# A change to a kernel

A Trainium2 kernel in Tile. Each change is traced through the code before it is run; then its result is given, and at the end why.

## The inputs

From the reference program:

~~~python
D_MODEL = 1024
BATCH = 1
SEQ = 256
DEPTH = 4
HEAD_DIM = 64
N_HEADS = D_MODEL // HEAD_DIM
SWA_KV_HEADS = max(1, N_HEADS // 8)
N_MIXERS = 3
SB_BLOCK = 128
MOBA_BLOCK = 256
MOBA_TOPK = 3
MOBA_QCHUNK = 16
SWA_WINDOW = 128
ROPE_THETA = 10000.0
D_FF = -(-8 * D_MODEL // (3 * 256)) * 256
EPS = 1e-6
kernel_name = "hybrid_sb_moba_swa_adaln_trunk"
_drawn_inputs = setup_inputs
def setup_inputs(seed: int = 0) -> dict:
    key = jax.random.key(seed)
    ks = jax.random.split(key, 20)
    d = D_MODEL
    hd = N_HEADS * HEAD_DIM
    n_sb, n_moba, n_swa = (DEPTH + 2) // 3, (DEPTH + 1) // 3, DEPTH // 3
    def nrm(k, shape, scale):
        return jax.random.normal(k, shape, jnp.float32) * scale
    return {
        "x": nrm(ks[0], (BATCH, SEQ, d), 1.0),
        "c": nrm(ks[1], (BATCH, d), 1.0),
        "ada_w": nrm(ks[2], (DEPTH, d, 6 * d), 0.5 * d ** -0.5),
        "ada_b": nrm(ks[3], (DEPTH, 6 * d), 0.02),
        "norm_gain": 1.0 + nrm(ks[4], (DEPTH, 2, d), 0.02),
        "ffn_w_gate": nrm(ks[5], (DEPTH, d, D_FF), d ** -0.5),
        "ffn_w_up": nrm(ks[6], (DEPTH, d, D_FF), d ** -0.5),
        "ffn_w_down": nrm(ks[7], (DEPTH, D_FF, d), D_FF ** -0.5),
        "sb_w_in": nrm(ks[8], (n_sb, d, 3 * hd), d ** -0.5),
        "sb_w_out": nrm(ks[9], (n_sb, hd, d), hd ** -0.5),
        "moba_w_in": nrm(ks[10], (n_moba, d, 3 * hd), d ** -0.5),
        "moba_qk_gain": 1.0 + nrm(ks[11], (n_moba, 2, HEAD_DIM), 0.02),
        "moba_w_out": nrm(ks[12], (n_moba, hd, d), hd ** -0.5),
        "swa_w_in": nrm(ks[13], (n_swa, d, (N_HEADS + 2 * SWA_KV_HEADS) * HEAD_DIM), d ** -0.5),
        "swa_qk_gain": 1.0 + nrm(ks[14], (n_swa, 2, HEAD_DIM), 0.02),
        "swa_sinks": nrm(ks[15], (n_swa, N_HEADS), 0.5),
        "swa_w_out": nrm(ks[16], (n_swa, hd, d), hd ** -0.5),
    }
def setup_inputs(seed=0):
    import zlib
    import numpy as np
    out = dict(_drawn_inputs(seed))
    spreads = {}
    factors = {'norm_gain': 4.028, 'moba_qk_gain': 8.0, 'swa_qk_gain': 8.0, 'swa_sinks': 200.0}
    for name, (base, spread) in spreads.items():
        noise = np.random.default_rng([zlib.crc32(name.encode()), seed]).standard_normal(out[name].shape)
        drawn = base * np.exp(spread * noise) if base else spread * noise
        out[name] = __import__('jax').numpy.asarray(drawn.astype(out[name].dtype))
    for name, factor in factors.items():
        out[name] = (out[name] * factor).astype(out[name].dtype)
    return out
~~~

## The kernel

This version passes the check below. Lines that stand in the diff are not repeated here, as marked.

~~~python
from contextlib import ExitStack
import numpy as np
import concourse.bass as bass
import concourse.tile as tile
from concourse import mybir
from concourse._compat import with_exitstack
F32 = mybir.dt.float32
F32R = mybir.dt.float32r
BF16 = mybir.dt.bfloat16
AF = mybir.ActivationFunctionType
ALU = mybir.AluOpType
AX = mybir.AxisListType
PSUM = bass.MemoryType.PSUM
P = 128
D = 1024
S = 256
KT = D // P
DEPTH = 4
NH = 16
HD = 64
DFF = 2816
FT = DFF // P
EPS = 1e-6
CH = 2048
NEG = -1.0e30
QK_SCALE = HD ** -0.5
LOG_EXP = "natural_log_exp_and_others"
SILU = "silu_and_others"
MIX = [i % 3 for i in range(DEPTH)]
MOD_ORDER = (
    [(c, k) for k in range(KT) for c in (1, 0)]
    + [(2, k) for k in range(KT)]
# ... lines 33 to 42 stand in the diff
    rawp = sb("raw", 5)
    hip = sb("whi", 3)
    lop = sb("wlo", 3)
    xpool = sb("x", 1)
    hpool = sb("h", 1)
    apool = sb("act", 22)
    opool = sb("tmp", 2)
    small = sb("small", 2)
    pp = ctx.enter_context(tc.tile_pool(name="ps", bufs=1, space=PSUM))
    PBUFS = {"pj": 1, "wo": 2, "z": 2, "at": 2, "o": 1}
    def ptile(tag):
        return pp.tile([P, 512], F32, tag=tag, name=f"ps_{tag}", bufs=PBUFS[tag])
    def atile(dt, name):
        return apool.tile([P, 512], dt, tag="act", name=name)
    total_w = sum(n_chunks(MIX[l]) for l in range(depth))
# ... lines 58 to 88 stand in the diff
            t = rawp.tile([P, CH], F32, tag="raw", name="raw")
            src = wst[e[1]] if e[0] == "w" else ada[e[1] * N_ADA + e[2]]
            nc.sync.dma_start(t, src)
            raws[state["dma"]] = t
            state["dma"] += 1
    def mod_at(l, c, k):
        i = MOD_ORDER.index((c, k))
        if not (l == 0 and i < 2 * KT):
            i = MOD_ORDER.index((c, KT - 1))
        prep(a_event[(l, i // 2)])
        return mod_col(l, c, k)
    def mod_col(l, c, k):
        return mods[l][:, c * KT + k : c * KT + k + 1]
    def ada_chunk(l, i, raw):
        if l not in mods:
            mods[l] = small.tile([P, 48], F32, tag="mod", name="mod")
# ... lines 105 to 114 stand in the diff
        elif cks[1][1] == KT - 1:
            todo = [(c, 0, KT) for c in sorted({c for c, _ in cks})]
        else:
            todo = []
        for c, k, n in todo:
            sl = slice(c * KT + k, c * KT + k + n)
            bsl = slice(l * 48 + sl.start, l * 48 + sl.stop)
            nc.vector.tensor_add(m[:, sl], m[:, sl], adab_sb[:, bsl])
            if c in (1, 4):
                g0 = (l * 2 + (c == 4)) * KT + k
                nc.vector.scalar_tensor_tensor(
                    m[:, sl], m[:, sl], 1.0, gain_sb[:, g0 : g0 + n], ALU.add, ALU.mult
                )
    def prep(n):
        n = min(n, len(events) - 1)
        while state["prep"] <= n:
            i = state["prep"]
            issue(i)
            e, raw = events[i], raws.pop(i)
            if e[0] == "a":
                ada_chunk(e[1], e[2], raw)
            else:
                hi = hip.tile([P, CH], F32R, tag="hi", name="hi")
                lo = lop.tile([P, CH], F32R, tag="lo", name="lo")
# ... lines 139 to 184 stand in the diff
            follow(u, tables["load"])
        tables["users"] = []
    def uses_table(ins):
        if tables["load"] is not None:
            follow(tables["load"], ins)
        tables["users"].append(ins)
        return ins
    acc = {}
    def sumsq(k):
        sq = opool.tile([P, S], F32, tag="sq", name="sq")
        nc.scalar.activation(sq, xT[k], AF.Square)
        if k == 0:
            acc["t"] = sq
        elif k < KT - 1:
            a = opool.tile([P, S], F32, tag="sqa", name="sqa")
            nc.vector.tensor_add(a, acc["t"], sq)
            acc["t"] = a
        if k == KT - 2:
            acc["p"] = ptile("at")
            nc.tensor.matmul(acc["p"][:, :S], mean_w, acc["t"], start=True, stop=False)
        if k == KT - 1:
            nc.tensor.matmul(acc["p"][:, :S], mean_w, sq, start=False, stop=True)
    def norm(l, sub):
        c_scale, c_shift = (1, 0) if sub == 0 else (4, 3)
        rstd = opool.tile([P, S], F32, tag="rstd", name="rstd")
        if sub == 0:
            table_set(LOG_EXP)
        uses_table(nc.scalar.activation(rstd, acc["p"][:, :S], AF.Ln, bias=eps_t))
        uses_table(nc.scalar.activation(rstd, rstd, AF.Exp, scale=-0.5))
        if sub == 1:
            table_set(SILU)
        hh, hl = [], []
        for k in range(KT):
            t = opool.tile([P, S], F32, tag="ht", name="ht")
# ... lines 219 to 230 stand in the diff
        nc.tensor.matmul(ps, whi, alo, start=False, stop=False, skip_group_check=True)
        nc.tensor.matmul(ps, wlo, ahi, start=False, stop=stop, skip_group_check=True)
    def tt3(ps, hhi, hlo, whi, wlo, start, stop):
        nc.tensor.matmul(ps, hhi, whi, start=start, stop=False, skip_group_check=True)
        nc.tensor.matmul(ps, hhi, wlo, start=False, stop=False, skip_group_check=True)
        nc.tensor.matmul(ps, hlo, whi, start=False, stop=stop, skip_group_check=True)
# ... lines 237 to 244 stand in the diff
                k = 2 * c + kk
                for j in range(2):
                    tok = slice(j * P, (j + 1) * P)
                    for n in range(2):
# ... lines 249 to 263 stand in the diff
        v = [[None, None], [None, None]]
        for j in range(2):
            for n in range(2):
                v[j][n] = atile(F32, "v")
                nc.scalar.copy(v[j][n], ps[j][n])
        return v
# ... lines 270 to 276 stand in the diff
            a = a_tiles[hh_]
            pt = ptile("at")
            for b in range(3):
# ... lines 280 to 292 stand in the diff
            rows = slice(hh_ * HD, (hh_ + 1) * HD)
            at = ats[hh_]
            nc.tensor.matmul(po[rows, 0:S], vf(1, h), at[:, P : 3 * P], start=True, stop=False, skip_group_check=True)
            nc.tensor.matmul(po[rows, 0:P], vf(0, h), at[:, 0:P], start=False, stop=True, skip_group_check=True)
        if pair % 2 == 0:
            oT["hi", pair // 2] = atile(F32R, "oth")
            oT["lo", pair // 2] = atile(F32R, "otl")
        cols = slice((pair % 2) * S, (pair % 2 + 1) * S)
        hi, lo = oT["hi", pair // 2][:, cols], oT["lo", pair // 2][:, cols]
        nc.scalar.copy(hi, po[:, :S])
        nc.vector.tensor_sub(lo, po[:, :S], hi.bitcast(F32))
    def o_of(part, k):
        return oT[part, k // 2][:, (k % 2) * S : (k % 2 + 1) * S]
    def out_proj_part(wbase, banks, ks, chunks):
        for k in ks:
            for c in chunks:
                whi, wlo = need(wbase + c)
                for j in range(2):
                    cols = slice(k * S + j * P, k * S + (j + 1) * P)
                    reg = banks[c][:, j * S : (j + 1) * S]
                    mm3(reg, whi[:, cols], wlo[:, cols], o_of("hi", k), o_of("lo", k), k == 0 and j == 0, k == KT - 1)
    def out_proj(l, wbase, last_step):
        banks = {0: ptile("wo"), 1: ptile("wo")}
        out_proj_part(wbase, banks, range(KT - 1), (0, 1))
        last_step()
        out_proj_part(wbase, banks, (KT - 1,), (0, 1))
        for c in (0, 1):
            for j in range(2):
                residual(l, 2, 2 * c + j, banks[c][:, j * S : (j + 1) * S])
        for c in (2, 3):
            bank = ptile("wo")
            whi, wlo = need(wbase + c)
            for j in range(2):
                for k in range(KT):
# ... lines 327 to 361 stand in the diff
                nc.scalar.activation(e, e, AF.Exp, scale=-1.0)
# ... lines 363 to 383 stand in the diff
        nc.sync.dma_start(gt, qkg[which].unsqueeze(0).to_broadcast([P, 2, HD]))
        rc = opool.tile([P, 2, 2, HD], F32, tag="ropec", name="ropec", bufs=1)
        nc.sync.dma_start(rc, ropec)
        tab = opool.tile([P, 2, 2, 2, HD], F32, tag="ropet", name="ropet", bufs=1)
        hf = HD // 2
        for qk in range(2):
            g = gt[:, qk, :]
            for j in range(2):
                nc.vector.tensor_mul(tab[:, j, qk, 0, :], rc[:, j, 0, :], g)
                nc.vector.tensor_mul(tab[:, j, qk, 1, 0:hf], rc[:, j, 1, 0:hf], g[:, hf:HD])
                nc.vector.tensor_mul(tab[:, j, qk, 1, hf:HD], rc[:, j, 1, hf:HD], g[:, 0:hf])
        return tab
    def rope(src, n, tab, j, qk, rstd):
        hf = HD // 2
        s3 = src.rearrange("p (h d) -> p h d", d=HD)
        sq = opool.tile([P, 512], F32, tag="rsq", name="rsq")
        sq3 = sq[:, : n * HD].rearrange("p (h d) -> p h d", d=HD)
        nc.scalar.activation(sq[:, : n * HD], src, AF.Square)
        ss = small.tile([P, 8], F32, tag="ss", name="ss")
        nc.vector.tensor_reduce(ss[:, :n], sq3, AX.X, ALU.add)
        y = atile(F32, "roped")
        y3 = y[:, : n * HD].rearrange("p (h d) -> p h d", d=HD)
        cos = tab[:, j, qk, 0, :].unsqueeze(1).to_broadcast([P, n, HD])
        nc.vector.tensor_mul(y3, s3, cos)
        for f in range(2):
            a, b = slice(f * hf, (f + 1) * hf), slice((1 - f) * hf, (2 - f) * hf)
            sn = tab[:, j, qk, 1, a].unsqueeze(1).to_broadcast([P, n, hf])
            nc.vector.tensor_mul(sq3[:, :, a], s3[:, :, b], sn)
        nc.vector.tensor_add(y3, y3, sq3)
        t = small.tile([P, 8], F32, tag="rst", name="rst")
        nc.vector.tensor_scalar(ss[:, :n], ss[:, :n], 1.0 / HD, EPS, ALU.mult, ALU.add)
        nc.scalar.activation(t[:, :n], ss[:, :n], AF.Ln)
        nc.scalar.activation(t[:, :n], t[:, :n], AF.Exp, scale=-0.5)
        u = small.tile([P, 8], F32, tag="rsu", name="rsu")
        nc.vector.tensor_mul(u[:, :n], ss[:, :n], t[:, :n])
        nc.vector.scalar_tensor_tensor(u[:, :n], u[:, :n], -0.5, t[:, :n], ALU.mult, ALU.mult)
        nc.vector.scalar_tensor_tensor(rstd, u[:, :n], 1.5, t[:, :n], ALU.add, ALU.mult)
        return y
    def softmax(p, q, kk, rows_k, qscale, mask, sink):
        tiles = []
        for hd in range(2):
# ... lines 425 to 431 stand in the diff
            sc = qscale[:, :, h]
            nb = small.tile([P, 2], F32, tag="nb", name="nb")
            es = None
            if sink is None:
                nc.vector.scalar_tensor_tensor(nb, mx, -1.0, sc, ALU.mult, ALU.mult)
            else:
                nc.vector.tensor_mul(mx, mx, sc)
                nc.vector.tensor_scalar(nb, mx, sink[:, h : h + 1], -1.0, ALU.max, ALU.mult)
                es = small.tile([P, 2], F32, tag="es", name="es")
                nc.scalar.activation(es, nb, AF.Exp, bias=sink[:, h : h + 1])
            a = opool.tile([P, 384], F32, tag="a", name="a", bufs=4)
            sm = small.tile([P, 2], F32, tag="sm", name="sm")
            nc.scalar.activation(a[:, 0:S], z[:, 0:S], AF.Exp, scale=sc[:, 0:1], bias=nb[:, 0:1], accum_out=sm[:, 0:1])
            nc.scalar.activation(a[:, S : S + P], z[:, S : S + P], AF.Exp, scale=sc[:, 1:2], bias=nb[:, 1:2], accum_out=sm[:, 1:2])
            if es is not None:
                nc.vector.tensor_add(sm, sm, es)
            nc.vector.reciprocal(sm, sm)
            nc.vector.tensor_scalar_mul(a[:, 0:S], a[:, 0:S], sm[:, 0:1])
            nc.vector.tensor_scalar_mul(a[:, S : S + P], a[:, S : S + P], sm[:, 1:2])
            tiles.append(a)
        return tiles
    def transposed(srcs):
        pt = ptile("at")
        for i, s in enumerate(srcs):
            nc.tensor.transpose(pt[:, i * P : (i + 1) * P], s, ident)
# ... lines 457 to 516 stand in the diff
            nc.scalar.copy(vt[:, j * P : (j + 1) * P], pkv[j][:, P:S])
            r = small.tile([P, 8], F32, tag="rk", name="rk")
            y = rope(pkv[j][:, 0:P], 2, tab, j, 1, r[:, 0:2])
            y3 = y[:, 0:P].rearrange("p (h d) -> p h d", d=HD)
            d = atile(F32, "kdup")
            d4 = d[:, 0:S].rearrange("p (h c d) -> p h c d", h=2, d=HD)
            for c in range(2):
                nc.vector.tensor_mul(d4[:, :, c, :], y3, r[:, 0:2].unsqueeze(2).to_broadcast([P, 2, HD]))
# ... lines 525 to 541 stand in the diff
            finish(p - 1)
        out_proj(l, wbase + 5, lambda: finish(7))
    def ffn(l, wbase, hh, hl):
        ahi = [atile(F32R, "ahi") for _ in range(FT // 2)]
        alo = [atile(F32R, "alo") for _ in range(FT // 2)]
        tags = ["pj", "z", "z", "at"]
        def evac(f, ps):
            cols = slice((f % 2) * S, (f % 2 + 1) * S)
            hi, lo = ahi[f // 2][:, cols], alo[f // 2][:, cols]
            s = opool.tile([P, S], F32, tag="silu", name="silu")
            uses_table(nc.scalar.activation(s, ps[:, 0:S], AF.Silu))
            nc.vector.tensor_mul(s, s, ps[:, S : 2 * S])
            nc.scalar.copy(hi, s)
            nc.vector.tensor_sub(lo, s, hi.bitcast(F32))
        banks = [ptile(tags[0]), ptile(tags[1])]
        ws = [need(wbase), need(wbase + 1, 1)]
        for k in range(KT):
            for c in range(2):
                for j in range(2):
                    cols = slice(k * S + j * P, k * S + (j + 1) * P)
                    mm3(banks[c][:, j * S : (j + 1) * S], ws[c][0][:, cols], ws[c][1][:, cols], hh[k], hl[k], k == 0 and j == 0, k == KT - 1)
        for c in range(2):
            evac(c, banks[c])
        for f in range(2, FT):
            whi, wlo = need(wbase + f)
            ps = ptile(tags[f % 4])
            for j in range(2):
                for k in range(KT):
                    cols = slice(k * S + j * P, k * S + (j + 1) * P)
                    mm3(ps[:, j * S : (j + 1) * S], whi[:, cols], wlo[:, cols], hh[k], hl[k], k == 0, k == KT - 1)
            evac(f, ps)
        for dt in range(KT):
            ps = ptile("wo")
            for k in range(FT):
                i = dt * FT + k
                whi, wlo = need(wbase + FT + i // 16)
                cols = slice((i % 16) * P, (i % 16 + 1) * P)
                half = slice((k % 2) * S, (k % 2 + 1) * S)
                mm3(ps[:, :S], whi[:, cols], wlo[:, cols], ahi[k // 2][:, half], alo[k // 2][:, half], k == 0, k == FT - 1)
            if l + 1 < depth:
                residual(l, 5, dt, ps[:, :S])
            else:
                nc.vector.scalar_tensor_tensor(xT[dt], ps[:, :S], mod_at(l, 5, dt), xT[dt], ALU.mult, ALU.add)
                nc.sync.dma_start(out[dt], xT[dt])
    for k in range(KT):
        sumsq(k)
    prep(3)
    wbase = 0
    for l in range(depth):
        hh, hl = norm(l, 0)
        (sb_layer, moba_layer, swa_layer)[MIX[l]](l, wbase, hh, hl)
        wbase += layer_w[l] - FT - FT // 2
        hh, hl = norm(l, 1)
        ffn(l, wbase, hh, hl)
        wbase += FT + FT // 2
def _k_major(w, ks):
    n = w.shape[1]
    t = w.reshape(-1, ks, P, n).transpose(0, 2, 1, 3)
    return t.reshape(t.shape[0], P, ks * n)
def _weights(inp, depth=DEPTH):
# ... lines 602 to 626 stand in the diff
        for f in range(FT):
            gu = np.concatenate([inp[n][l][:, f * P : (f + 1) * P] for n in ("ffn_w_gate", "ffn_w_up")], 1)
            out += list(_k_major(gu, KT))
        dn = inp["ffn_w_down"][l].reshape(FT, P, KT, P).transpose(2, 0, 1, 3).reshape(FT // 2, 16, P, P)
        out += list(dn.transpose(0, 2, 1, 3).reshape(FT // 2, P, CH))
    return np.ascontiguousarray(np.stack(out))
def _arrays(inp, depth=DEPTH):
    arr = {}
    arr["wst"] = _weights(inp, depth)
    aw = []
    for l in range(depth):
        tiles = inp["ada_w"][l].T.reshape(6, KT, P, D)
# ... lines 639 to 648 stand in the diff
    inv = f32(1.0) / (f32(10000.0) ** (np.arange(0, HD, 2, dtype=f32) / f32(HD)))
    ang = (np.arange(S, dtype=f32)[::-1, None] * inv[None, :]).astype(f32)
    cos, sin = np.cos(ang).astype(f32), np.sin(ang).astype(f32)
    tab = np.stack([np.concatenate([cos, cos], 1), np.concatenate([-sin, sin], 1)], 1)
# ... lines 653 to 667 stand in the diff
    arrays = _arrays({k: np.asarray(v) for k, v in inputs.items()})
    nc = bacc.Bacc("TRN2", target_bir_lowering=False, num_devices=1)
    args = [
        nc.dram_tensor(n, arrays[n].shape, mybir.dt.from_np(arrays[n].dtype), kind="ExternalInput").ap() for n in _NAMES
    ]
    args.append(nc.dram_tensor("out", (KT, P, S), F32, kind="ExternalOutput").ap())
    with tile.TileContext(nc) as tc:
        trunk(tc, *args)
    r = run_bass_kernel_spmd(nc, [arrays], core_ids=[0])
    got = r.results[0]["out"]
    return np.ascontiguousarray(got.reshape(D, S).T[::-1])[None]
~~~

## The check

Each version is built for the chip and then run in the instruction-level simulator with its race detector on. The run must end, and the outputs must be finite and agree with the reference within bounds. A version can fail by a data race, a semaphore race, a deadlock, NaN or inf, wrong values, a read of memory that it has not written, or a refusal by the build. The simulator fills memory that was never written with NaN and refuses most reads of bytes that still belong to an earlier tile. Tile gives a tile its slot at its first write; tiles of one tag take their slots in the order in which the code first writes them, while other ready work may be reordered; a deadlock over slots is found when the kernel is built.

## Change 1, to the kernel above

~~~diff
--- before.py
+++ after.py
@@ -33,10 +33,12 @@
     + [(c, k) for k in range(KT) for c in (4, 3)]
     + [(5, k) for k in range(KT)]
 )
+MIXER_ADA = {3: 20}
+FFN_ADA = [16, 16, 8, 0]
 def n_chunks(kind):
     return {0: 4 + 8 + 4, 1: 4 + 8 + 4, 2: 4 + 1 + 4}[kind] + FT + FT // 2
 @with_exitstack
-def trunk(ctx: ExitStack, tc, wst, ada, xin, cin, adab, gain, qkg, sinks, ropec, consts, scanreset, maskb, out, depth=DEPTH):
+def trunk(ctx: ExitStack, tc, wst, ada, xin, cin, small0, small1, masks, qkg, sinks, ropec, out, depth=DEPTH):
     nc = tc.nc
     sb = lambda name, bufs: ctx.enter_context(tc.tile_pool(name=name, bufs=bufs))
     cpool = sb("const", 1)
@@ -58,31 +60,39 @@
     layer_w = [n_chunks(MIX[l]) for l in range(depth)]
     N_ADA = len(MOD_ORDER) // 2
     events = []
+    queue = [("a", l, i) for l in range(depth) for i in range(N_ADA)]
     w = 0
     for l in range(depth):
-        queue = [("a", 0, i) for i in range(N_ADA)] if l == 0 else []
-        queue += [("a", l + 1, i) for i in range(N_ADA)] if l + 1 < depth else []
         n_att = layer_w[l] - FT - FT // 2
-        for i in range(layer_w[l]):
-            if l == 0 and i < 4:
-                take, before = 2, True
-            elif i < n_att:
-                take, before = (1 if l == 0 or i % 3 == 2 else 0), False
-            else:
-                take, before = -(-len(queue) // (layer_w[l] - i)), False
-            ads, queue = queue[:take], queue[take:]
-            events += ads + [("w", w)] if before else [("w", w)] + ads
-            w += 1
-        assert not queue
+        if l == 0:
+            for i in range(KT):
+                events += [queue.pop(0), ("w", w)]
+                w += 1
+        done = KT if l == 0 else 0
+        for slots, last in ((n_att - done, (l, MIXER_ADA.get(l, 20))), (FT + FT // 2, (l + 1, FFN_ADA[l]))):
+            n_ada = sum(e[1:] < last for e in queue)
+            for i in range(slots):
+                events.append(("w", w))
+                w += 1
+                for _ in range((i + 1) * n_ada // slots - i * n_ada // slots):
+                    events.append(queue.pop(0))
+    assert not queue
     w_event = {e[1]: n for n, e in enumerate(events) if e[0] == "w"}
     a_event = {(e[1], e[2]): n for n, e in enumerate(events) if e[0] == "a"}
     raws = {}
     split = {}
     mods = {}
-    state = {"dma": 0, "prep": 0}
+    state = {"dma": 0, "prep": 0, "after": {}}
     cact = cpool.tile([P, D], F32, name="cact")
-    adab_sb = cpool.tile([P, DEPTH * 48], F32, name="adab")
-    gain_sb = cpool.tile([P, DEPTH * 2 * KT], F32, name="gain")
+    def follow(a, b):
+        tc.add_manual_dep(
+            b.ins, a.ins.name,
+            mybir.DependencyInfo(mybir.DependencyClass.NoSync, mybir.DependencyReason.DATA),
+            reason="table set order",
+        )
+    def filler(engine, ins):
+        if engine in state["after"]:
+            follow(state["after"][engine], ins)
     def issue(n):
         while state["dma"] <= min(n, len(events) - 1):
             e = events[state["dma"]]
@@ -105,10 +115,10 @@
         m = mods[l]
         for j in range(2):
             c, k = MOD_ORDER[2 * i + j]
-            nc.vector.scalar_tensor_tensor(
+            filler("v", nc.vector.scalar_tensor_tensor(
                 raw[:, j * D : (j + 1) * D], raw[:, j * D : (j + 1) * D], 1.0, cact,
                 ALU.mult, ALU.mult, accum_out=mod_col(l, c, k),
-            )
+            ))
         cks = [MOD_ORDER[2 * i], MOD_ORDER[2 * i + 1]]
         if l == 0 and i < KT:
             todo = [(c, k, 1) for c, k in cks]
@@ -139,46 +149,39 @@
                 H = CH // 2
                 for j in range(2):
                     cols = slice(j * H, (j + 1) * H)
-                    nc.scalar.copy(hi[:, cols], raw[:, cols])
-                    nc.vector.tensor_sub(lo[:, cols], raw[:, cols], hi[:, cols].bitcast(F32))
+                    filler("s", nc.scalar.copy(hi[:, cols], raw[:, cols]))
+                    filler("v", nc.vector.tensor_sub(lo[:, cols], raw[:, cols], hi[:, cols].bitcast(F32)))
                 split[e[1]] = (hi, lo)
             state["prep"] += 1
             issue(i + 4)
     def need(wi, ahead=2):
         prep(w_event[min(wi + ahead, total_w - 1)])
         return split[wi]
-    issue(0)
     craw = rawp.tile([P, CH], F32, tag="raw", name="raw")
     nc.sync.dma_start(craw[:, :D], cin.to_broadcast([P, D]))
-    xT = []
-    for k in range(KT):
-        t = xpool.tile([P, S], F32, name=f"x{k}")
-        nc.sync.dma_start(t, xin[k])
-        xT.append(t)
-    nc.sync.dma_start(adab_sb, adab)
-    nc.sync.dma_start(gain_sb, gain)
-    con = cpool.tile([P, 3 * P], F32, name="con")
-    nc.sync.dma_start(con, consts)
-    ident, mean_w, strict_T = (con[:, i * P : (i + 1) * P] for i in range(3))
-    scan_reset_sb = cpool.tile([P, 384], F32, name="scanreset")
-    nc.sync.dma_start(scan_reset_sb, scanreset)
-    nc.sync.dma_start(craw[:, D : D + S], maskb)
+    early = cpool.tile([P, P + DEPTH * 64], F32, name="early")
+    nc.sync.dma_start(early, small0)
+    mean_w = early[:, 0:P]
+    adab_sb = early[:, P : P + DEPTH * 48]
+    gain_sb = early[:, P + DEPTH * 48 :]
+    xall = xpool.tile([P, KT * S], F32, name="x")
+    nc.sync.dma_start(xall, xin)
+    xT = [xall[:, k * S : (k + 1) * S] for k in range(KT)]
+    issue(2)
+    late = cpool.tile([P, P + 384], F32, name="late")
+    nc.sync.dma_start(late, small1)
+    ident, scan_reset = late[:, 0:P], late[:, P:]
+    nc.sync.dma_start(craw[:, D : D + 3 * P], masks)
     identb = cpool.tile([P, P], BF16, name="identb")
     nc.vector.tensor_copy(identb, ident)
-    window_b = cpool.tile([P, S], BF16, name="windowb")
-    nc.vector.tensor_copy(window_b, craw[:, D : D + S])
-    causal_b = window_b[:, 0:P]
+    mask_b = cpool.tile([P, 3 * P], BF16, name="maskb")
+    nc.vector.tensor_copy(mask_b, craw[:, D : D + 3 * P])
+    causal_b, window_b, strict_b = mask_b[:, 0:P], mask_b[:, 0 : 2 * P], mask_b[:, 2 * P :]
     eps_t = cpool.tile([P, 1], F32, name="eps")
     nc.vector.memset(eps_t, EPS)
     sink_sb = cpool.tile([P, NH], F32, name="sinks")
     nc.sync.dma_start(sink_sb, sinks.to_broadcast([P, NH]))
     tables = {"users": [nc.scalar.activation(cact, craw[:, :D], AF.Silu)], "load": None}
-    def follow(a, b):
-        tc.add_manual_dep(
-            b.ins, a.ins.name,
-            mybir.DependencyInfo(mybir.DependencyClass.NoSync, mybir.DependencyReason.DATA),
-            reason="table set order",
-        )
     def table_set(name):
         tables["load"] = nc.scalar.preload_act_table_set(name)
         for u in tables["users"]:
@@ -219,12 +222,14 @@
             nc.vector.scalar_tensor_tensor(t, xT[k], mod_at(l, c_scale, k), rstd, ALU.mult, ALU.mult)
             hi = hpool.tile([P, S], F32R, tag=f"hh{k}", name="hh")
             lo = hpool.tile([P, S], F32R, tag=f"hl{k}", name="hl")
-            nc.scalar.activation(hi, t, AF.Identity, bias=mod_at(l, c_shift, k))
-            nc.vector.scalar_tensor_tensor(
+            ins_hi = nc.scalar.activation(hi, t, AF.Identity, bias=mod_at(l, c_shift, k))
+            ins_lo = nc.vector.scalar_tensor_tensor(
                 lo, t, mod_at(l, c_shift, k), hi.bitcast(F32), ALU.add, ALU.subtract
             )
             hh.append(hi)
             hl.append(lo)
+            last = {"s": ins_hi, "v": ins_lo}
+        state["after"] = last
         return hh, hl
     def mm3(ps, whi, wlo, ahi, alo, start, stop):
         nc.tensor.matmul(ps, whi, ahi, start=start, stop=False, skip_group_check=True)
@@ -237,8 +242,8 @@
     def residual(l, c_gate, dt, ps):
         nc.vector.scalar_tensor_tensor(xT[dt], ps, mod_at(l, c_gate, dt), xT[dt], ALU.mult, ALU.add)
         sumsq(dt)
-    def wide_proj(wbase, hh, hl):
-        ps = [[ptile("pj"), ptile("wo")], [ptile("wo"), ptile("z")]]
+    def wide_proj(wbase, hh, hl, tags):
+        ps = [[ptile(tags[0]), ptile(tags[1])], [ptile(tags[2]), ptile(tags[3])]]
         for c in range(4):
             whi, wlo = need(wbase + c)
             for kk in range(2):
@@ -249,15 +254,15 @@
                         cols = slice(kk * D + n * 512, kk * D + (n + 1) * 512)
                         tt3(ps[j][n], hh[k][:, tok], hl[k][:, tok], whi[:, cols], wlo[:, cols], k == 0, k == KT - 1)
         return ps
-    def half_proj(wbase, hh, hl):
-        ps = [ptile("wo"), ptile("wo")]
+    def half_proj(wbase, hh, hl, tags):
+        ps = [ptile(tags[0]), ptile(tags[1])]
         for c in range(2):
             whi, wlo = need(wbase + c)
-            for kk in range(4):
-                k = 4 * c + kk
-                cols = slice(kk * 512, (kk + 1) * 512)
-                for j in range(2):
-                    tok = slice(j * P, (j + 1) * P)
+            for j in range(2):
+                tok = slice(j * P, (j + 1) * P)
+                for kk in range(4):
+                    k = 4 * c + kk
+                    cols = slice(kk * 512, (kk + 1) * 512)
                     tt3(ps[j], hh[k][:, tok], hl[k][:, tok], whi[:, cols], wlo[:, cols], k == 0, k == KT - 1)
         return ps
     def evac_v(ps):
@@ -270,7 +275,7 @@
     def v_of(v, j, h):
         return v[j][h // 8][:, (h % 8) * HD : (h % 8 + 1) * HD]
     oT = {}
-    def apply_v(pair, a_tiles, vf, masked):
+    def apply_v(pair, a_tiles, vf):
         po = ptile("o")
         ats = []
         for hh_ in range(2):
@@ -280,13 +285,10 @@
                 blk = slice(b * P, (b + 1) * P)
                 nc.tensor.transpose(pt[:, blk], a[:, blk], ident)
             at = opool.tile([P, 384], F32, tag="aT", name="aT", bufs=3)
-            if masked:
-                src = pt[:, 0:384].rearrange("p (b t) -> p b t", t=P)[:, 0::2, :]
-                dst = at[:, 0:384].rearrange("p (b t) -> p b t", t=P)[:, 0::2, :]
-                nc.vector.tensor_mul(dst, src, strict_T.unsqueeze(1).to_broadcast([P, 2, P]))
-                nc.scalar.copy(at[:, P : 2 * P], pt[:, P : 2 * P])
+            if hh_ == 0:
+                nc.scalar.copy(at, pt[:, :384])
             else:
-                nc.scalar.copy(at, pt[:, :384])
+                nc.vector.tensor_copy(at, pt[:, :384])
             ats.append(at)
         for hh_ in range(2):
             h = 2 * pair + hh_
@@ -327,35 +329,52 @@
                     cols = slice(k * S + j * P, k * S + (j + 1) * P)
                     mm3(bank[:, j * S : (j + 1) * S], whi[:, cols], wlo[:, cols], o_of("hi", k), o_of("lo", k), k == 0, k == KT - 1)
                 residual(l, 2, 2 * c + j, bank[:, j * S : (j + 1) * S])
-    def scores(ps, q, k, rows, mask=None):
-        m = mask is not None
-        nc.tensor.matmul(ps[:, 0:S], q[rows, 0:P], k[rows, 0:S], start=True, stop=not m, skip_group_check=True)
-        nc.tensor.matmul(ps[:, S : S + P], q[rows, P:S], k[rows, P:S], start=False, stop=not m, skip_group_check=True)
-        if m:
-            nc.tensor.matmul(ps[:, 0 : mask.shape[1]], identb, mask, start=False, stop=True, skip_group_check=True)
-            nc.tensor.matmul(ps[:, S : S + P], identb, causal_b, start=False, stop=True, skip_group_check=True)
+    def scores(ps, q, k, rows, mask, diag):
+        nc.tensor.matmul(ps[:, 0:S], q[rows, 0:P], k[rows, 0:S], start=True, stop=False, skip_group_check=True)
+        nc.tensor.matmul(ps[:, S : S + P], q[rows, P:S], k[rows, P:S], start=False, stop=False, skip_group_check=True)
+        nc.tensor.matmul(ps[:, 0 : mask.shape[1]], identb, mask, start=False, stop=True, skip_group_check=True)
+        nc.tensor.matmul(ps[:, S : S + P], identb, diag, start=False, stop=True, skip_group_check=True)
     def sb_layer(l, wbase, hh, hl):
-        v = evac_v(wide_proj(wbase, hh, hl))
         qk = {}
         at = {}
-        def proj(p):
+        def evac_qk(p, ps):
+            t = opool.tile([P, 512], F32, tag="qkT", name="qkT", bufs=4)
+            nc.scalar.activation(t[:, 0:S], ps[:, 0:S], AF.Copy, scale=QK_SCALE)
+            nc.vector.tensor_copy(t[:, S : 2 * S], ps[:, S : 2 * S])
+            qk[p] = t
+        pq = [ptile(t) for t in ("pj", "z", "z", "at")]
+        pv = [[ptile("wo"), ptile("wo")], [ptile("o"), ptile("at")]]
+        for k in range(KT):
+            whi, wlo = need(wbase + k)
+            for p in range(4):
+                for j in range(2):
+                    cols = slice(D + p * S + j * P, D + p * S + (j + 1) * P)
+                    mm3(pq[p][:, j * S : (j + 1) * S], whi[:, cols], wlo[:, cols], hh[k], hl[k], k == 0 and j == 0, k == KT - 1)
+            for j in range(2):
+                tok = slice(j * P, (j + 1) * P)
+                for n in range(2):
+                    cols = slice(n * 512, (n + 1) * 512)
+                    tt3(pv[j][n], hh[k][:, tok], hl[k][:, tok], whi[:, cols], wlo[:, cols], k == 0, k == KT - 1)
+        for p in range(4):
+            evac_qk(p, pq[p])
+        v = evac_v(pv)
+        open_proj = {}
+        def proj(p, j):
             whi, wlo = need(wbase + 4 + p)
-            ps = ptile("pj")
-            for j in range(2):
-                for k in range(KT):
-                    cols = slice(k * S + j * P, k * S + (j + 1) * P)
-                    mm3(ps[:, j * S : (j + 1) * S], whi[:, cols], wlo[:, cols], hh[k], hl[k], k == 0, k == KT - 1)
-            q = opool.tile([P, S], F32, tag="qT", name="qT")
-            kk = opool.tile([P, S], F32, tag="kT", name="kT")
-            nc.scalar.activation(q, ps[:, 0:S], AF.Copy, scale=QK_SCALE)
-            nc.scalar.copy(kk, ps[:, S : 2 * S])
-            qk[p] = (q, kk)
+            if j == 0:
+                open_proj[p] = ptile("pj")
+            ps = open_proj[p]
+            for k in range(KT):
+                cols = slice(k * S + j * P, k * S + (j + 1) * P)
+                mm3(ps[:, j * S : (j + 1) * S], whi[:, cols], wlo[:, cols], hh[k], hl[k], k == 0, k == KT - 1)
+            if j == 1:
+                evac_qk(p, open_proj.pop(p))
         def weights(p):
-            q, kk = qk.pop(p)
+            t = qk.pop(p)
             tiles = []
             for hd in range(2):
                 z = ptile("z")
-                scores(z, q, kk, slice(hd * HD, (hd + 1) * HD))
+                scores(z, t[:, 0:S], t[:, S : 2 * S], slice(hd * HD, (hd + 1) * HD), strict_b, strict_b)
                 zz = z[:, 0:384]
                 e = opool.tile([P, 384], F32, tag="e", name="e", bufs=3)
                 nc.scalar.activation(e, zz, AF.Abs)
@@ -363,21 +382,21 @@
                 nc.scalar.activation(e, e, AF.Ln, bias=1.0)
                 nc.vector.scalar_tensor_tensor(e, zz, 0.0, e, ALU.max, ALU.add)
                 a = opool.tile([P, 384], F32, tag="a", name="a", bufs=4)
-                nc.vector.tensor_tensor_scan(a, scan_reset_sb, e, 0.0, ALU.mult, ALU.add)
+                nc.vector.tensor_tensor_scan(a, scan_reset, e, 0.0, ALU.mult, ALU.add)
                 nc.vector.tensor_sub(a, zz, a)
                 nc.scalar.activation(a, a, AF.Exp)
                 tiles.append(a)
             at[p] = tiles
         def finish(p):
-            apply_v(p, at.pop(p), lambda j, h: v_of(v, j, h), True)
+            apply_v(p, at.pop(p), lambda j, h: v_of(v, j, h))
+        halves = [(p, j) for p in range(4, 8) for j in range(2)]
         for p in range(8):
-            proj(p)
-            if p >= 2:
-                finish(p - 2)
-            if p >= 1:
-                weights(p - 1)
-        weights(7)
-        finish(6)
+            weights(p)
+            for _ in range(2 if p == 0 else 1):
+                if halves:
+                    proj(*halves.pop(0))
+            if p:
+                finish(p - 1)
         out_proj(l, wbase + 12, lambda: finish(7))
     def rope_tables(which):
         gt = opool.tile([P, 2, HD], F32, tag="qkg", name="qkg", bufs=1)
@@ -425,7 +444,7 @@
             h = 2 * p + hd
             rows = slice(hd * HD, (hd + 1) * HD)
             z = ptile("z")
-            scores(z, q, kk, rows, mask)
+            scores(z, q, kk, rows, mask, causal_b)
             mx = small.tile([P, 2], F32, tag="mx", name="mx")
             nc.vector.tensor_reduce(mx[:, 0:1], z[:, 0:S], AX.X, ALU.max)
             nc.vector.tensor_reduce(mx[:, 1:2], z[:, S : S + P], AX.X, ALU.max)
@@ -457,60 +476,57 @@
         return pt
     def moba_layer(l, wbase, hh, hl):
         tab = rope_tables(0)
-        v = evac_v(wide_proj(wbase, hh, hl))
         qs = small.tile([P, 2, NH], F32, tag="qscale", name="qscale")
         q, k = {}, {}
-        def proj_q(n):
-            ps = half_proj(wbase + 4 + 4 * n, hh, hl)
-            for j in range(2):
-                r = small.tile([P, 8], F32, tag="rq", name="rq")
-                q[j, n] = rope(ps[j], 8, tab, j, 0, r)
-                nc.vector.tensor_scalar_mul(qs[:, j, 8 * n : 8 * n + 8], r, QK_SCALE)
-        def proj_k(n):
-            ps = half_proj(wbase + 6 + 4 * n, hh, hl)
-            for j in range(2):
-                r = small.tile([P, 8], F32, tag="rk", name="rk")
-                y = rope(ps[j], 8, tab, j, 1, r)
-                y3 = y.rearrange("p (h d) -> p h d", d=HD)
-                nc.vector.tensor_mul(y3, y3, r.unsqueeze(2).to_broadcast([P, 8, HD]))
-                k[j, n] = y
+        def rope_q(n, j, ps):
+            r = small.tile([P, 8], F32, tag="rq", name="rq")
+            q[j, n] = rope(ps, 8, tab, j, 0, r)
+            nc.vector.tensor_scalar_mul(qs[:, j, 8 * n : 8 * n + 8], r, QK_SCALE)
+        def rope_k(n, j, ps):
+            r = small.tile([P, 8], F32, tag="rk", name="rk")
+            y = rope(ps, 8, tab, j, 1, r)
+            y3 = y.rearrange("p (h d) -> p h d", d=HD)
+            nc.vector.tensor_mul(y3, y3, r.unsqueeze(2).to_broadcast([P, 8, HD]))
+            k[j, n] = y
         at = {}
         def weights(p):
             n, cols = p // 4, slice((p % 4) * P, (p % 4 + 1) * P)
             pt = transposed([q[0, n][:, cols], q[1, n][:, cols], k[0, n][:, cols], k[1, n][:, cols]])
-            qk = opool.tile([P, 512], F32, tag="qkT", name="qkT")
-            nc.vector.tensor_copy(qk, pt)
+            qk = opool.tile([P, 512], F32, tag="qkT", name="qkT", bufs=4)
+            nc.scalar.copy(qk, pt)
             at[p] = softmax(p, qk[:, 0:S], qk[:, S : 2 * S], None, qs, causal_b, None)
         def finish(p):
-            apply_v(p, at.pop(p), lambda j, h: v_of(v, j, h), False)
-        proj_q(0)
-        proj_k(0)
-        proj_q(1)
+            apply_v(p, at.pop(p), lambda j, h: v_of(v, j, h))
+        ps = wide_proj(wbase, hh, hl, ("pj", "wo", "wo", "o"))
+        for j in range(2):
+            rope_k(0, j, ps[j][1])
+            rope_q(0, j, ps[j][0])
+        pv = wide_proj(wbase + 4, hh, hl, ("z", "z", "at", "at"))
+        v = evac_v(pv)
         weights(0)
+        pq = half_proj(wbase + 8, hh, hl, ("wo", "wo"))
+        for j in range(2):
+            rope_q(1, j, pq[j])
         weights(1)
         finish(0)
-        proj_k(1)
+        pk = half_proj(wbase + 10, hh, hl, ("pj", "wo"))
+        for j in range(2):
+            rope_k(1, j, pk[j])
         for p in range(2, 8):
             weights(p)
             finish(p - 1)
         out_proj(l, wbase + 12, lambda: finish(7))
     def swa_layer(l, wbase, hh, hl):
         tab = rope_tables(1)
-        ps = wide_proj(wbase, hh, hl)
         qs = small.tile([P, 2, NH], F32, tag="qscale", name="qscale")
         q = {}
-        whi, wlo = need(wbase + 4)
-        pkv = [ptile("z"), ptile("at")]
+        whi, wlo = need(wbase)
+        pkv = [ptile("z"), ptile("z")]
         for k in range(KT):
             cols = slice(k * S, (k + 1) * S)
             for j in range(2):
                 tok = slice(j * P, (j + 1) * P)
                 tt3(pkv[j][:, :S], hh[k][:, tok], hl[k][:, tok], whi[:, cols], wlo[:, cols], k == 0, k == KT - 1)
-        for n in range(2):
-            for j in range(2):
-                r = small.tile([P, 8], F32, tag="rq", name="rq")
-                q[j, n] = rope(ps[j][n], 8, tab, j, 0, r)
-                nc.vector.tensor_scalar_mul(qs[:, j, 8 * n : 8 * n + 8], r, QK_SCALE)
         vt = atile(F32, "vkv")
         kd = []
         for j in range(2):
@@ -525,17 +541,25 @@
             kd.append(d)
         pt = transposed([kd[0][:, 0:P], kd[1][:, 0:P], kd[0][:, P:S], kd[1][:, P:S]])
         kT = atile(F32, "kTdup")
-        nc.vector.tensor_copy(kT, pt)
+        nc.scalar.copy(kT, pt)
+        def proj_q(n, tags):
+            ps = half_proj(wbase + 1 + 2 * n, hh, hl, tags)
+            for j in range(2):
+                r = small.tile([P, 8], F32, tag="rq", name="rq")
+                q[j, n] = rope(ps[j], 8, tab, j, 0, r)
+                nc.vector.tensor_scalar_mul(qs[:, j, 8 * n : 8 * n + 8], r, QK_SCALE)
         at = {}
         def weights(p):
             n, cols = p // 4, slice((p % 4) * P, (p % 4 + 1) * P)
             pt = transposed([q[0, n][:, cols], q[1, n][:, cols]])
-            qT = opool.tile([P, S], F32, tag="qT", name="qT")
-            nc.vector.tensor_copy(qT, pt[:, :S])
+            qT = opool.tile([P, 512], F32, tag="qkT", name="qkT", bufs=4)[:, 0:S]
+            nc.scalar.copy(qT, pt[:, :S])
             kk = kT[:, (p // 4) * S : (p // 4 + 1) * S]
             at[p] = softmax(p, qT, kk, None, qs, window_b, sink_sb)
         def finish(p):
-            apply_v(p, at.pop(p), lambda j, h: vt[:, j * P + (h // 8) * HD : j * P + (h // 8 + 1) * HD], False)
+            apply_v(p, at.pop(p), lambda j, h: vt[:, j * P + (h // 8) * HD : j * P + (h // 8 + 1) * HD])
+        proj_q(0, ("wo", "wo"))
+        proj_q(1, ("pj", "o"))
         weights(0)
         for p in range(1, 8):
             weights(p)
@@ -602,25 +626,25 @@
     out = []
     for l in range(depth):
         kind, j = l % 3, l // 3
+        pair = lambda w, p: w[:, np.r_[p * P : (p + 1) * P, D + p * P : D + (p + 1) * P]]
         if kind == 0:
             w = inp["sb_w_in"][j]
-            out += list(_k_major(w[:, 2 * D :], 2))
-            for p in range(8):
-                cols = np.r_[p * P : (p + 1) * P, D + p * P : D + (p + 1) * P]
-                out += list(_k_major(w[:, cols], KT))
+            out += list(_k_major(np.concatenate([w[:, 2 * D :]] + [pair(w, p) for p in range(4)], 1), 1))
+            for p in range(4, 8):
+                out += list(_k_major(pair(w, p), KT))
             wo = inp["sb_w_out"][j]
         elif kind == 1:
             w = inp["moba_w_in"][j]
+            out += list(_k_major(w[:, np.r_[0:512, D : D + 512]], 2))
             out += list(_k_major(w[:, 2 * D :], 2))
-            for n in range(2):
-                for b in range(2):
-                    c0 = b * D + n * 512
-                    out += list(_k_major(w[:, c0 : c0 + 512], 4))
+            out += list(_k_major(w[:, 512:D], 4))
+            out += list(_k_major(w[:, D + 512 : 2 * D], 4))
             wo = inp["moba_w_out"][j]
         else:
             w = inp["swa_w_in"][j]
-            out += list(_k_major(w[:, :D], 2))
             out += list(_k_major(w[:, D:], KT))
+            out += list(_k_major(w[:, :512], 4))
+            out += list(_k_major(w[:, 512:D], 4))
             wo = inp["swa_w_out"][j]
         for c in range(4):
             out += list(_k_major(wo[:, c * S : (c + 1) * S], KT))
@@ -639,10 +663,11 @@
         for i in range(0, len(MOD_ORDER), 2):
             aw.append(np.concatenate([tiles[MOD_ORDER[i]], tiles[MOD_ORDER[i + 1]]], 1))
     arr["ada"] = np.ascontiguousarray(np.stack(aw))
-    arr["xin"] = np.ascontiguousarray(inp["x"][0, ::-1].T.reshape(KT, P, S))
+    arr["xin"] = np.ascontiguousarray(inp["x"][0, ::-1].T.reshape(KT, P, S).transpose(1, 0, 2).reshape(P, KT * S))
     arr["cin"] = np.ascontiguousarray(inp["c"].reshape(1, D))
-    arr["adab"] = np.ascontiguousarray(inp["ada_b"].reshape(DEPTH * 48, P).T)
-    arr["gain"] = np.ascontiguousarray(inp["norm_gain"].reshape(DEPTH * 2 * KT, P).T)
+    adab = inp["ada_b"].reshape(DEPTH * 48, P).T
+    gain = inp["norm_gain"].reshape(DEPTH * 2 * KT, P).T
+    arr["small0"] = np.ascontiguousarray(np.concatenate([np.full((P, P), 1.0 / D, np.float32), adab, gain], 1))
     arr["qkg"] = np.ascontiguousarray(np.concatenate([inp["moba_qk_gain"], inp["swa_qk_gain"]], 0))
     arr["sinks"] = np.ascontiguousarray(inp["swa_sinks"].reshape(1, NH))
     f32 = np.float32
@@ -653,15 +678,14 @@
     arr["ropec"] = np.ascontiguousarray(tab.reshape(2, P, 2, HD).transpose(1, 0, 2, 3))
     r, c = np.arange(P)[:, None], np.arange(P)[None, :]
     eye = (r == c).astype(f32)
-    arr["consts"] = np.concatenate([eye, np.full((P, P), 1.0 / D, f32), (r > c).astype(f32)], 1)
     causal = np.where(c >= r, 0.0, NEG).astype(f32)
     window = np.where(c < r, 0.0, NEG).astype(f32)
-    pos = np.concatenate([np.arange(S), np.arange(P)])[None, :]
-    reset = (pos != np.arange(P)[:, None] + 1).astype(f32)
-    arr["scanreset"] = reset
-    arr["maskb"] = np.concatenate([causal, window], 1)
+    strict = np.where(c > r, 0.0, NEG).astype(f32)
+    reset = np.broadcast_to((np.arange(384) != S).astype(f32), (P, 384))
+    arr["small1"] = np.ascontiguousarray(np.concatenate([eye, reset], 1))
+    arr["masks"] = np.concatenate([causal, window, strict], 1)
     return arr
-_NAMES = ["wst", "ada", "xin", "cin", "adab", "gain", "qkg", "sinks", "ropec", "consts", "scanreset", "maskb"]
+_NAMES = ["wst", "ada", "xin", "cin", "small0", "small1", "masks", "qkg", "sinks", "ropec"]
 def kernel(**inputs):
     import concourse.bacc as bacc
     from concourse.bass_utils import run_bass_kernel_spmd
~~~

### Trace

1. Hunks, in order.
 - `MIXER_ADA`, `FFN_ADA`: new constants. The `trunk` signature swaps its inputs for `small0`, `small1`, `masks`.
 - Event list: a new interleave of `("a", l, i)` and `("w", w)`. It fixes the order in tags `raw` (5), `hi` (3) and `lo` (3).
 - `follow` moves up. `filler` adds NoSync edges on the prep work.
 - Constants: `early`, `late`, `xall`, `mask_b` replace the older tiles.
 - `norm` records its last ScalarE and VectorE instructions.
 - `wide_proj`, `half_proj` take PSUM tags. `half_proj` swaps its loops.
 - `apply_v` drops the multiply by `strict_T`. `scores` always masks.
 - `sb_layer`: eight chunks of 128 input rows feed eight banks, then pairs 4 to 7 are projected in halves.
 - `moba_layer`, `swa_layer`: reordered, with new tags.
 - Host: `_weights`, `_arrays`, `_NAMES` repacked.

2. Event counts. `MOD_ORDER` has 16+8+16+8 = 48 entries, so `N_ADA` = 24. `layer_w` is 49, 49, 42, 49, with `n_att` 16, 16, 9, 16. Layer 0 takes a0..a7 alternating with w0..w7, then 12 ada events over 8 slots, then 4+16 over 33. Layer 1 takes 4, then 4+16. Layer 2 takes 4, then 4+8. Layer 3 takes 12 in the mixer, then the remaining 4 over 33. The queue ends empty and the assert holds.

3. Start of layer 0: does `norm(0, 0)` run too far ahead of the `hi` slots? `mod_at(0, 1, 7)` prepares event (0,7), which lies after w0..w6. The `hi` of w3 needs the slot of w0. The readers of w0 are the k=0 matmuls alone, because the new packing is `_k_major(..., 1)`, and they need only `hh[0]`, `hl[0]`. Those come from a0 and `rstd`, both free of w3. The chain goes on: w4 needs k=1, and so on. `state["after"]` is still `{}` in this norm, so no filler edge points forward. No cycle stands here.

4. Banks of the first stage in `sb_layer`: pj 1, z 2, at 1, wo 2, o 1, at 1, giving 8 against `PBUFS` 1+2+2+2+1 = 8. The `at` bank of `sumsq` is freed by the Ln read. In the pq banks, start is at k==0 and j==0 only; half j=1 finds its bits clear and overwrites. The pv banks use one region each. This is the accumulation rule of the Trainium skill's PSUM page, and it is kept.

5. Strict mask. Masked entries become about -1e30. Abs gives 1e30, Exp with scale -1 gives 0, Ln(0+1) gives 0, and max(z,0)+0 is 0. The scan therefore adds nothing until c > r. `reset` is 0 at position 256, where the second query block starts. The final Exp of -1e30 gives 0. Row 127 of block 1 is wholly masked and gives zeros. With `np.where(c > r, ...)`, the result matches the old `strict_T` factor, and nothing becomes infinite.

6. Constants. `early` has 128+192+64 = 384 columns and `DEPTH * 64` = 256 fits. `craw` columns D..D+383 lie within 2048. Each view is written by its DMA before a read. SBUF: the four old constants took 4096 bytes, the two new ones 1536+2048; `mask_b` adds 256. `qkT` takes 4×2 KiB, where qT, kT and qkT took 8 KiB. Space does not grow.

7. Host order against use. For moba, chunks 0..3 hold q half 0 and k half 0, 4..7 v, 8..9 q half 1, 10..11 k half 1; the code reads `wbase`, `+4`, `+8`, `+10`. For swa, chunk 0 is kv, 1..2 and 3..4 are q; `wbase + 1 + 2 * n` agrees. For sb, chunk k has v in columns 0..1023 and pair p at `D + p * S`. All agree.

8. Where does layer 3 place its last gate event? The slot rule `(i + 1) * 4 // 33 - i * 4 // 33` is 1 at i = 8, 16, 24 and 32. So (3,20) follows FFN chunk 8, (3,21) chunk 16, (3,22) chunk 24, and (3,23) follows chunk 32, the last weight chunk of all. In the old list every layer 3 event was placed during layer 2.

9. Who asks for (3,23), and when? The final loop has `nc.vector.scalar_tensor_tensor(xT[dt], ps[:, :S], mod_at(l, 5, dt), ...)`. For l=3, `mod_at` sets `i = MOD_ORDER.index((5, KT - 1))` = 47, so the event is 23, already at dt=0. At that point the matmuls have read FFN chunks 22 and 23 (i = 0..21, `i // 16`), and `need` with ahead 2 has prepared up to 25. `prep(a_event[(3, 23)])` now writes the splits of 26..32 and then the ada chunk. The bias add for c=5 is also issued only there (`cks[1][1] == KT - 1`).

10. Slots after that call. `hi` has 3, so chunk n takes the slot of n-3:
 - 26 takes the slot of 23, whose last readers are in dt=1 (i = 22..31).
 - 27 takes the slot of 24 (i = 32..47), read by dt=1 and dt=2.
 - 28 takes the slot of 25 (i = 48..63), read by dt=2 (i = 44..65).
 
 Does (3,23) need those splits? Its `raw` is the last of the tag, and `raw` has 5 slots. The five before it are w28..w32, so it takes the slot of w28. That slot is free only after both the copy into hi28 and the subtraction into lo28 have read it.

11. Can dt=2 run first? `ps = ptile("wo")` has 2 slots: dt=0, dt=1, then dt=2 needs the bank of dt=0. The reader of that bank is the `scalar_tensor_tensor` of dt=0, which needs the gate column from (3,23). The circle is: gate of dt=0 → raw of (3,23) → split of w28 → hi slot of w25 → matmuls of dt=2 → bank of dt=0 → gate of dt=0. No reordering of other ready work opens it, since first writes within a tag keep code order.

12. Do other layers have this? In layers 0 and 1 the FFN holds 20 events over 33 slots, so event 23 comes by slot 6; in layer 2 it is 12 over 33, so by slot 10. Both precede the down projection. In layer 3's mixer, event 11 is the fourth of 12 over 16, after chunk 5, well before `residual`. Event 19 follows chunk 15, and `norm(3, 1)` comes after all of those readers. Only the final gate is placed too late.

13. Weighing. Masks, packing, banks and the opening stage close. The slot cycle in the last FFN is certain on every schedule and is met while slots are assigned, before any value is computed. Forecast: the build reports a deadlock at the down projection of layer 3.

Verdict before the run: it deadlocks (chance of passing: 4 in 100).

### Result

The version deadlocked.

~~~text
DeadlockException: Deadlock detected!
Tile hi_13645 (needed by I-13647, InstTensorCopy from kernel.py::152) is waiting for a slot of tag 'hi' (without tag= or offset=, a tile's tag is its name) of pool 'whi' (bufs=3); all of that tag's slots are held by hi_13551, hi_13611, hi_13637.
Tile ps_wo_13761 (needed by I-13762, InstMatmult from kernel.py::235) is waiting for a slot of tag 'wo' of pool 'ps' (bufs=2); all of that tag's slots are held by ps_wo_13550, ps_wo_13692.
Tile raw_13659 (needed by I-13660, InstDMACopy from kernel.py::101) is waiting for a slot of tag 'raw' (without tag= or offset=, a tile's tag is its name) of pool 'raw' (bufs=5); all of that tag's slots are held by raw_13557, raw_13609, raw_13617, raw_13643, raw_13651.
If the tiles on a line above must be live at the same time, raise bufs= for their tag or give some of them another tag.
  line 698, in kernel: with tile.TileContext(nc) as tc:
~~~

## Trying a fix

Steps 8 to 11 found this: `hi_13645` waits on three held `hi` slots, `ps_wo_13761` on both `wo` banks, `raw_13659` on five `raw` slots. A repair must place event (3,23) before the down projection. `MIXER_ADA`, whose entry for layer 3 merely repeats the default 20, can do so.

~~~diff
--- before.py
+++ after.py
@@ -34,5 +34,5 @@
     + [(5, k) for k in range(KT)]
 )
-MIXER_ADA = {3: 20}
+MIXER_ADA = {3: 24}
 FFN_ADA = [16, 16, 8, 0]
 def n_chunks(kind):
~~~

Layer 3's mixer now takes events 8 to 23, one after each of its 16 weight chunks, and its FFN takes none. The queue still empties. Event 11 follows chunk 3 and event 19 chunk 11, so both gates and `norm(3, 1)` find their columns earlier. The final gate no longer calls for new splits, and no space is added. The remaining risk is a value, race or slot fault that the deadlock hid. Chance of passing: 86 in 100.

The patched version passed the check.

The run confirms that placing (3,23) ahead of the down projection removes the deadlock, and that the patched version agrees with the reference in the simulator; it was not run on a chip. The patch cures the fault for the check. It gives up spreading the last four ada events over layer 3's FFN, so that mixer takes 16 instead of 12. The try says that a repair must place (3,23) before the down projection, which is too strict: by step 10 the event could stand just behind w26, whose split waits only for the matmuls of dt=1. `FFN_ADA[2]` set to 24 would place the event earlier as well; that was not run. No hunk was tested alone.

## Why change 1 failed

Two points decide the case: tiles of one tag are first written in code order, as the check's description says, and a slot stays held until its readers finish. A gate may therefore not lie behind splits whose slots are freed only by matmuls that wait for that gate, where its own `raw` needs the slot of one of those chunks. Before the change, the event list placed every event of layer 3 during layer 2, so `mod_at` in the last down projection found its event already prepared and forced no split.

On a chip. The build stops while the instructions are being ordered, so no program exists and nothing reaches a chip.

The trace in hindsight. The forecast of a deadlock was right. Steps 8 to 11 decided it, and they hold. Recounted: slots 8, 16, 24, 32; chunks prepared to 25; the raw of (3,23) in the slot of w28. The circle in step 11 runs through w28 and w25. The message shows the knot one chunk earlier, 27 waiting for 24, which step 10 also lists: `hi_13551` is the split of w24, the first one after the dt=0 bank `ps_wo_13550`, and `hi_13611` and `hi_13637` are those of w25 and w26. That first result confirmed the late final gate but did not settle steps 4, 5 and 7, on banks, masks and packing. For these the pass of the patched version speaks, since its one edited line touches only the event placement.

To carry over. When a change reorders one prefetch list that feeds several slot-limited tags, find for each consumer the last event its call forces, and check that the splits in front of that event for which its own tile's first write must wait need no slot whose readers wait, directly or through another slot such as a bank, for that consumer. Readers that merely come later in the code, as those of dt=1 do here, are harmless.
